# A change to a kernel

A Trainium2 kernel in Tile. Each change is traced through the code before it is run; then its result is given, and at the end why.

## The inputs

From the reference program:

~~~python
D_MODEL = 1024
BATCH = 1
SEQ = 1024
DEPTH = 2
DEC_BATCH = 8
DEC_SEQ = 8
PAST_LEN = 1024
PAGE_SIZE = 128
N_MIXERS = 2
N_HEADS = 16
N_KV_HEADS = 4
HEAD_DIM = 64
Q_PER_KV = N_HEADS // N_KV_HEADS
WINDOW = 128
BLOCK = 128
ROT_DIM = HEAD_DIM // 4
ROPE_THETA = 500000.0
CHUNK = 128
SGU_GROUPS = 4
D_SGU = 2 * D_MODEL
SGU_GROUP_DIM = D_SGU // SGU_GROUPS
D_FF = 2816
CONV_W = 3
N_ATTN_LAYERS = (DEPTH + 1) // 2
N_SGU_LAYERS = DEPTH // 2
QKV_DIM = (N_HEADS + 2 * N_KV_HEADS) * HEAD_DIM
EPS = 1e-6
kernel_name = 'hybrid_swa_sink_sgu_convffn_step'
_drawn_inputs = setup_inputs
def setup_inputs(seed: int = 0) -> dict:
    key = jax.random.key(seed)
    ks = jax.random.split(key, 32)
    f32 = jnp.float32
    def nrm(k, shape, scale):
        return jax.random.normal(k, shape, f32) * scale
    cache_win = min(WINDOW, PAST_LEN)
    return {
        'x_prompt': nrm(ks[0], (BATCH, SEQ, D_MODEL), 1.0),
        'x_sample': nrm(ks[1], (DEC_BATCH, DEC_SEQ, D_MODEL), 1.0),
        'c_prompt': nrm(ks[2], (BATCH, D_MODEL), 1.0),
        'c_sample': nrm(ks[3], (DEC_BATCH, D_MODEL), 1.0),
        'cache_k': nrm(ks[4], (N_ATTN_LAYERS, DEC_BATCH, cache_win, N_KV_HEADS, HEAD_DIM), 1.0),
        'cache_v': nrm(ks[5], (N_ATTN_LAYERS, DEC_BATCH, cache_win, N_KV_HEADS, HEAD_DIM), 1.0),
        'state_conv': nrm(ks[6], (DEPTH, DEC_BATCH, CONV_W - 1, 2 * D_FF), 1.0),
        'w_ada': nrm(ks[7], (DEPTH, D_MODEL, 6 * D_MODEL), 0.5 * D_MODEL ** -0.5),
        'b_ada': nrm(ks[8], (DEPTH, 6 * D_MODEL), 0.02),
        'norm_mix': 1.0 + nrm(ks[9], (DEPTH, D_MODEL), 0.05),
        'norm_ffn': 1.0 + nrm(ks[10], (DEPTH, D_MODEL), 0.05),
        'w_qkv': nrm(ks[11], (N_ATTN_LAYERS, D_MODEL, QKV_DIM), D_MODEL ** -0.5),
        'b_qkv': nrm(ks[12], (N_ATTN_LAYERS, QKV_DIM), 0.02),
        'attn_sink': nrm(ks[13], (N_ATTN_LAYERS, N_HEADS), 0.5),
        'w_o': nrm(ks[14], (N_ATTN_LAYERS, N_HEADS * HEAD_DIM, D_MODEL), (N_HEADS * HEAD_DIM) ** -0.5),
        'w_sgu_in': nrm(ks[15], (N_SGU_LAYERS, D_MODEL, 2 * D_SGU), D_MODEL ** -0.5),
        'b_sgu_in': nrm(ks[16], (N_SGU_LAYERS, 2 * D_SGU), 0.02),
        'sgu_ln_g': 1.0 + nrm(ks[17], (N_SGU_LAYERS, D_SGU), 0.05),
        'sgu_ln_b': nrm(ks[18], (N_SGU_LAYERS, D_SGU), 0.02),
        'w_spatial': nrm(ks[19], (N_SGU_LAYERS, SGU_GROUPS, CHUNK, CHUNK), CHUNK ** -0.5),
        'b_spatial': 1.0 + nrm(ks[20], (N_SGU_LAYERS, SGU_GROUPS, CHUNK), 0.1),
        'w_sgu_out': nrm(ks[21], (N_SGU_LAYERS, D_SGU, D_MODEL), D_SGU ** -0.5),
        'w_up': nrm(ks[22], (DEPTH, D_MODEL, 2 * D_FF), D_MODEL ** -0.5),
        'conv_w': nrm(ks[23], (DEPTH, CONV_W, 2 * D_FF), CONV_W ** -0.5),
        'conv_b': nrm(ks[24], (DEPTH, 2 * D_FF), 0.02),
        'w_down': nrm(ks[25], (DEPTH, D_FF, D_MODEL), D_FF ** -0.5),
        'norm_final': 1.0 + nrm(ks[26], (D_MODEL,), 0.05),
    }
def setup_inputs(seed=0):
    import zlib
    import numpy as np
    out = dict(_drawn_inputs(seed))
    spreads = {}
    factors = {'b_qkv': 2.98,
     'attn_sink': 8.0,
     'b_sgu_in': 2.678,
     'sgu_ln_b': 2.847,
     'b_spatial': 2.727,
     'conv_b': 6.922}
    for name, (base, spread) in spreads.items():
        noise = np.random.default_rng([zlib.crc32(name.encode()), seed]).standard_normal(out[name].shape)
        drawn = base * np.exp(spread * noise) if base else spread * noise
        out[name] = __import__('jax').numpy.asarray(drawn.astype(out[name].dtype))
    for name, factor in factors.items():
        out[name] = (out[name] * factor).astype(out[name].dtype)
    return out
~~~

## The kernel

This version passes the check below. Parts that the changes do not touch are left out, as marked.

~~~python
from contextlib import ExitStack
import numpy as np
import concourse.bacc as bacc
import concourse.bass as bass
import concourse.tile as tile
from concourse import mybir
from concourse.bass_utils import run_bass_kernel_spmd
F32 = mybir.dt.float32
F32R = mybir.dt.float32r
AF = mybir.ActivationFunctionType
ALU = mybir.AluOpType
AX = mybir.AxisListType
PSUM = bass.MemoryType.PSUM
DRAM = bass.MemoryType.DRAM
D, SEQ, NB, NT = 1024, 1024, 8, 8
T = SEQ + NB * NT
DFF, DSGU = 2816, 2048
NJ, NS = DFF // 128, DSGU // 128
EPS = 1e-6
NEG = -1e30
CH = ((0, 384), (384, 384), (768, 320))
FF_BLOCKS = [4, 4, 4, 4, 2, 4]
SG_BLOCKS = [4, 4, 4, 4]
NSLOT = 37
VLAST = 3
VW = (2, 3)
FRA, FRB = 1, 2
CHF = ((0, 416), (416, 416), (832, 256))
# ... lines 29 to 35 stand in the diff
SH1, SC1, G1, SH2, SC2, G2 = range(6)
ORD = (0, 2, 1, 3, 4, 6, 5, 7)
def head_order():
    o = []
    for s in range(2):
        for p in range(4):
            o += [8 * s + p, 8 * s + 4 + p]
    return o
def ada_fill(i):
    n = 4 * (len(FF_BLOCKS) - 1)
    return range(48 * i // n, 48 * (i + 1) // n)
def start_order():
    o = []
    for q in range(4):
        o += [("A", q, 0), ("A", q, 1), ("x", q), ("W", q)]
    return o + [("S", i) for i in range(4)] + [("x", 8)] + [("S", i) for i in range(4, 8)] + [("x", 4), ("x", 5)]
START = start_order()
def plan():
    u = []
    for e in START:
        if e[0] == "A":
            u += [(("adaq", e[1], e[2]), 1024)]
        elif e[0] == "S":
            u += [(("ada", 0, SH1, e[1]), 1024)]
        elif e[0] == "W":
            u += [(("qkv", 2, e[1]), 1024)]
    for n in (0, 1):
        u += [(("qkv", n, kp), 1024) for kp in range(4)]
# ... lines 64 to 75 left out
    def ffn(l):
        r = []
        for j in range(NJ):
            if j < NCV:
                r += [(("up", l, j), 1024), (("up", l, NJ + j), 1024)]
# ... lines 81 to 91 left out
def lay_weights(inp):
# ... lines 93 to 98 left out
    up = np.asarray(inp["w_up"])
# ... lines 100 to 116 left out
    for key, _ in plan():
# ... lines 118 to 131 left out
        elif k == "up":
            a = mtile(up[key[1]], key[2])
        elif k in ("ua", "ub"):
            if key[1] == 2:
                a = mblock(sin, (key[2], key[2] + 1), k == "ub")
            else:
                a = mblock(up[key[1]], (key[2], NJ + key[2]), k == "ub")
# ... lines 139 to 142 left out
        parts.append(np.ascontiguousarray(a).reshape(-1))
# ... lines 144 to 156 left out
def lay_inputs(inp):
# ... lines 158 to 199 left out
    r["tri"] = (i[:, None] <= i[None, :]).astype(f32)
# ... lines 201 to 223 left out
class Stream:
# ... lines 225 to 247 left out
    def split(s):
# ... lines 249 to 261 left out
        early = key[0] == "up" and key[2] % NJ == 0
# ... lines 263 to 268 left out
        if key[0] in ("qkv", "sguv", "up"):
            eng = nc.vector
        elif key[0] == "up":
# ... lines 272 to 283 left out
    def take(s, kind):
        i = s.nu
        s.nu += 1
        while s.ns <= i:
            s.split()
        key, c = s.units[i]
        assert key[0] == kind, (key, kind)
        return (key,) + s.hl.pop(i)
HP = 200
def build(nc, tc, a, ctx):
    V, A, G, PE, SP = nc.vector, nc.scalar, nc.gpsimd, nc.tensor, nc.sync
    hand = ExitStack()
    hand.enter_context(tc.manual_schedule())
    cp = ctx.enter_context(tc.tile_pool(name="const", bufs=1))
    sp = ctx.enter_context(tc.tile_pool(name="slots", bufs=NSLOT))
# ... lines 299 to 302 left out
    pp = ctx.enter_context(tc.tile_pool(name="ps", bufs=8, space=PSUM))
    ws = Stream(nc, a["wts"], rp, wp)
    def bank(name="b"):
        return pp.tile([128, 512], F32, name=name, tag="b")
    def banks(n, name="b"):
        return [bank(name) for _ in range(n)]
    def slot(shape, dt=F32, name="s"):
# ... lines 310 to 317 left out
    ws.first = lambda: slot([128, 1024], name="raw0")
    ws.parts = lambda: slot([128, 1024], F32R, name="whl")
# ... lines 320 to 340 left out
    def cv(name, l=None, n=None):
        o = CST_OFF[name]
        if l is None:
# ... lines 344 to 354 left out
    A.activation(first_sqrt, ones[:, 0:1], AF.Sqrt)
# ... lines 356 to 368 left out
    def ada_unit(un=None):
        (_, l, part, k), w, _ = un or ws.take("ada")
# ... lines 371 to 380 left out
        def copy():
            sb.append(slot([128, 256], name="adasb"))
# ... lines 383 to 386 left out
        def add():
# ... lines 388 to 392 left out
            if part in (SC1, SC2):
                nm = cv("norm_mix" if part == SC1 else "norm_ffn", l, 8)(0, 8)
                V.scalar_tensor_tensor(m, m, 1.0, nm.unsqueeze(2).broadcast_to([128, 8, 9]),
                                       op0=ALU.add, op1=ALU.mult)
        pend.append([copy, select, add])
    def bc_t(m, k=None):
        if k is None:
# ... lines 400 to 403 left out
    def rstd_a(ss, w, pool):
        ps = bank("rs")
        cols = [(i, min(128, w - i * 128)) for i in range((w + 127) // 128)]
        for i, n in cols:
            mm(ps[:n, 384 + i:385 + i], ss[:, i * 128:i * 128 + n], ones[:, 0:1], True, True)
# ... lines 409 to 411 left out
        while k < len(cols):
# ... lines 413 to 416 left out
            A.activation(r[:n, k:e], ps[:n, 384 + k:384 + e], AF.Sqrt, scale=1.0 / D, bias=EPS)
            V.reciprocal(r[:n, k:e], r[:n, k:e])
# ... lines 419 to 423 left out
        ps, dg, cols, w = st
# ... lines 425 to 427 left out
    def token_rstd(ss, w, pool):
        return rstd_b(rstd_a(ss, w, pool))
    def acc():
        return banks(3, "acc")
# ... lines 432 to 435 left out
    def mm3(o, w, xh, xl, chunks, k, nk):
        wh, wl = w
        for wt, xt, z in ((wh, xh, 0), (wh, xl, 1), (wl, xh, 2)):
            for c in chunks:
                mm(o(c), wt, part(xt, c), k == 0 and z == 0, k == nk - 1 and z == 2)
    def add_gated(m, ps, g, chunks):
        with tc.high_priority(offset=HP):
            add_gated_(m, ps, g, chunks)
    def add_gated_(m, ps, g, chunks):
        gp = g[:, m, 8:9]
        for c, p in zip(chunks, ps):
            w = 384 if c < 2 else 256
            xv = x[m][:, CH[c][0]:CH[c][0] + w]
            V.scalar_tensor_tensor(xv, p[:, 0:w], gp, xv, op0=ALU.mult, op1=ALU.add)
            if c == 2:
                t = sm.tile([128, 8, 8], F32, name="gs", tag="gs")
                V.tensor_mul(t, v88(p[:, 256:320]), bc_t(g, m))
                V.tensor_add(v88(xs[:, m, :]), v88(xs[:, m, :]), t)
    with ExitStack() as p1:
        cp1 = p1.enter_context(tc.tile_pool(name="c1", bufs=1))
        sm = p1.enter_context(tc.tile_pool(name="sm1", bufs=2))
        kS = cp1.tile([128, 2, 64], F32, name="kS")
        def wt(t):
            return 128 if t < 8 else 64
        rs = cp1.tile([128, 9], F32, name="rs")
        sst = {}
        def pre_a(t):
            w = wt(t)
            sq = slot([128, 8, w], name="sq")
            G.tensor_mul(sq, u[t], u[t])
            sst[t] = sq
        def pre_r(t):
            w = wt(t)
            sq = sst[t]
            ss = sm.tile([128, 128], F32, name="ss", tag="ss", bufs=1)
            V.reduce_sum(ss[:, :w], sq.rearrange("p k t -> p t k"), axis=AX.X)
            sst[t] = ss
        def pre_b(t, ps):
            mm(ps[:wt(t), t:t + 1], sst.pop(t)[:, :wt(t)], ones[:, 0:1], True, True)
        def pre_c(ps, t0, t1):
            n = wt(t0)
            A.activation(rs[:n, t0:t1], ps[:n, t0:t1], AF.Sqrt, scale=1.0 / D, bias=EPS)
            V.reciprocal(rs[:n, t0:t1], rs[:n, t0:t1])
        sink = cp1.tile([128, 16], F32, name="sink")
        sink_s = cp1.tile([64, 2], F32, name="sink_s")
        nsink = cp1.tile([128, 16], F32, name="nsink")
        nsink_s = cp1.tile([64, 2], F32, name="nsink_s")
        bm = cp1.tile([32, 4], F32, name="bm")
        brow = {}
        def bias_row(n):
            brow[n] = slot([128, 1024], name=f"brow{n}")
            SP.dma_start(brow[n][:, 0:512], a["bqkv"][0:1, n * 512:n * 512 + 512].broadcast_to([128, 512]))
        rope = slot([128, 9, 32], name="rope")
        mask = cp1.tile([128, 256], F32, name="mask")
        hT, shsb = {}, {}
        def shift_copy(n, ps):
            shsb[n] = slot([128, 512], name="shsb")
            A.copy(shsb[n][64:66, :], ps[64:66, :])
        def shift_row(n):
            pt = bank("shr")
            mm(pt, ones[64:66, :], shsb.pop(n)[64:66, :], True, True)
            V.tensor_add(brow[n][:, 512:1024], pt, brow[n][:, 0:512])
        def h_new(t):
            if t < 8:
                hT[t] = slot([128, 8, 128], F32R, name="hhi"), slot([128, 8, 128], F32R, name="hlo")
            else:
                hs = slot([128, 1040], F32R, name="hs")
                hT[t] = hs[:, 0:528].rearrange("p (k c) -> p k c", c=66), hs[:, 528:1040].rearrange("p (k c) -> p k c", c=64)
        def h_pair(t, k0, k1):
# ... lines 505 to 507 left out
            for k in range(k0, k1):
                V.scalar_tensor_tensor(hT[t][1][:, k, :], u[t][:, k, :], sc[:, k, 8:9],
                                       hT[t][0][:, k, :].bitcast(F32), op0=ALU.mult, op1=ALU.subtract)
# ... lines 511 to 524 left out
        def qkv_mm(ps, t, un, kp):
            hi, lo = hT[t]
            wh, wl = (q.rearrange("p (k n) -> p k n", n=512) for q in un[kp][1:])
# ... lines 528 to 532 left out
                mm(o, hi[:, k, :], wl[:, kk, :], False, k == 7)
        NPRE = 6
        un2, yb, todo, done = [], {}, {}, []
        mods[0, SC1] = mp.tile([128, 8, 9], F32, name="mod", tag="m")
        def later(r, f):
            todo.setdefault(r, []).append(f)
        def scale_unit(q, half, w):
            if half == 0:
                ada_ps["q"] = bank("adaq")
            wv = w.rearrange("p (k n) -> p k n", n=256)
            for kk in range(4):
                mm(ada_ps["q"][kk * 32:kk * 32 + 32, 0:256], cp32[:, 4 * half + kk, :], wv[:, kk, :], half == 0, half == 1)
        def scale_copy():
            ada_ps["sb"] = slot([128, 256], name="adasb")
            A.copy(ada_ps["sb"], ada_ps["q"][:, 0:256])
        def scale_select():
            for i in range(2):
                mm(ada_ps["q"][:, i * 9:i * 9 + 9], ada_ps["sb"][:, i * 128:i * 128 + 128], sel, True, True)
        def scale_add(q):
            ap = ada_ps["q"]
            m = mods[0, SC1][:, 2 * q:2 * q + 2, :]
            b = cv("b_ada", 0, 48)(SC1 * 8 + 2 * q, 2).unsqueeze(2).broadcast_to([128, 2, 9])
            V.tensor_add(m, ap[:, 0:18].rearrange("p (k c) -> p k c", c=9), b)
            nm = cv("norm_mix", 0, 8)(2 * q, 2).unsqueeze(2).broadcast_to([128, 2, 9])
            V.scalar_tensor_tensor(m, m, 1.0, nm, op0=ALU.add, op1=ALU.mult)
        ev = {e: i for i, e in enumerate(START)}
        lag = [2, 3, 3, 3]
        work = sorted((max(ev["x", t], ev["A", q, 1] + lag[q] + 1, ev["W", q]) + 1, q, t)
# ... lines 561 to 567 stand in the diff
        ready = []
        r = 0
        last = max(e for e, q in enumerate(START) if q[0] == "S")
        def sample_mm():
            ps = bank("y")
# ... lines 573 to 579 stand in the diff
        later(last + 7, lambda: h_pair(NPRE, 4, 8))
        later(last + 6, lambda: pre_a(NPRE))
        later(last + 9, lambda: pre_r(NPRE))
        while r < len(START) or work or ready or todo:
            load(r + 4)
            if r == len(START) - 6:
                bias_row(2)
                SP.dma_start(rope, a["rope"])
            if r == len(START) - 4:
                for t in range(NPRE, 8):
                    load_x(t)
# ... lines 591 to 597 stand in the diff
                    later(r + 6, lambda: sample_scale(sst.pop("s8")))
            elif e[0] == "A":
                ws.split()
                _, w, _ = ws.take("adaq")
                later(r + 1, lambda q=e[1], h=e[2], w=w: scale_unit(q, h, w))
                if e[2] == 1:
                    later(r + lag[e[1]] - 1, scale_copy)
            elif e[0] == "W":
                ws.split()
                un2.append(ws.take("qkv"))
            elif e[0] == "S":
                ws.split()
                un_s = ws.take("ada")
                later(r + 2, lambda u_=un_s: ada_unit(u_))
                if e[1] == 7:
                    later(r + 4, lambda: stage(0))
                    later(r + 5, lambda: (stage(1), stage(2)))
            for f in todo.pop(r, ()):
                f()
            if ready:
                q, t = ready.pop(0)
                if t not in yb:
                    yb[t] = bank("y")
                qkv_mm(yb[t], t, un2, q)
            if work and work[0][0] <= r:
                _, q, t = work.pop(0)
                if t not in hT:
                    h_new(t)
                h_pair(t, 2 * q, 2 * q + 2)
                ready.append((q, t))
# ... lines 628 to 633 left out
        def tok_evac(n, t, ps):
            M = 128 if t < 8 else 64
            yt = slot([128, 768], name="y")
            y = yt[:, 0:512]
            if t < 8:
                V.scalar_tensor_tensor(y, ps, rs[:, t:t + 1], brow[n][:, 512:1024], op0=ALU.mult, op1=ALU.add)
# ... lines 640 to 642 left out
            yv = y[:M, :nh * 64].rearrange("p (h d) -> p h d", d=64)
            ra, rb = (yt[:, o:o + 128].rearrange("p (h d) -> p h d", d=16) for o in (512, 640))
            def tb(o, w):
                return rope[:M, t, o:o + w].unsqueeze(1).broadcast_to([M, nh, w])
            G.tensor_mul(ra[:M, :nh], yv[:, :, 0:16], tb(0, 16))
            G.tensor_mul(rb[:M, :nh, 0:8], yv[:, :, 8:16], tb(16, 8))
            G.tensor_mul(rb[:M, :nh, 8:16], yv[:, :, 0:8], tb(24, 8))
            G.tensor_add(yv[:, :, 0:16], ra[:M, :nh], rb[:M, :nh])
            return y
        def tok_tr(n, t, y):
            M = wt(t)
            tv = bank("tp").rearrange("p (i m) -> p i m", m=128)
            for i in range(2 if n == 2 else 4):
                PE.transpose(tv[:, i, :M], y[:M, i * 128:i * 128 + 128], ident[:M, :M])
# ... lines 657 to 693 left out
        def sm_max(it, R, w0, w, ns, sk, wd, mk):
# ... lines 695 to 702 left out
            V.scalar_tensor_tensor(nm, mx, -0.125, ns, op0=ALU.mult, op1=ALU.min)
            V.tensor_add(es, nm, sk)
        def sm_exp(it, wd):
            w0, w, R = it.cols
            mx, nm, su, es, r = (it.st[:R, i, :] for i in range(5))
            for h in range(4):
                p = it.P[:R, h, w0:w0 + w]
                A.activation(p, p, AF.Exp, bias=nm[:, h:h + 1], scale=0.125, accum_out=su[:, h:h + 1])
            A.activation(es, es, AF.Exp)
        def sm_div(it):
# ... lines 713 to 715 left out
            V.reciprocal(r, r)
            for h in range(4):
                p = it.P[:R, h, w0:w0 + w]
                G.tensor_scalar(p, p, r[:, h:h + 1], 1.0, op0=ALU.mult, op1=ALU.mult)
        class Prompt(Item):
# ... lines 721 to 728 left out
            def stS(i):
                i.ps = banks(2, "sc")
# ... lines 731 to 747 left out
            def stT(i):
                i.tp = banks(2, "tp")
# ... lines 750 to 774 left out
        class Sample(Item):
# ... lines 776 to 798 left out
            def stS(i):
                i.ps = banks(2, "sc")
# ... lines 801 to 814 left out
            def stT(i):
                i.tp = banks(2, "tp")
# ... lines 817 to 858 left out
        def proj(i, z):
# ... lines 860 to 862 left out
            if c == 0 and m % 2 == 0:
                wo["w"] = ws.take("out")[1:]
# ... lines 865 to 871 left out
            through.append((m, c, ps))
# ... lines 873 to 876 left out
        def proj_x(m):
            xm = slot([128, SEQ], name=f"x{m}")
            SP.dma_start(xm, a["xT"][:, m, 0:SEQ])
            x.append(xm)
        def at_(i):
            def at(k):
                return items[i - k] if 0 <= i - k < NI else None
            if at(-3) is not None and isinstance(at(-3), Sample):
# ... lines 885 to 906 left out
            if at(-2) is not None and isinstance(at(-2), Sample):
# ... lines 908 to 912 left out
            if ADA0 <= i < ADA0 + 7:
# ... lines 914 to 916 left out
                if i < ADA0 + 4:
                    pair = [ws.take("ada") for _ in range(2)]
                    for un in pair:
                        ada_unit(un)
# ... lines 921 to 937 left out
        steps = [(2, t) for t in range(NPRE, 8)] + [(n, t) for n in (0, 1) for t in (8, 0, 1, 2, 3, 4, 5, 6, 7)]
        yps = [(2, 8, yb.pop(8))] + [(2, t, yb.pop(t)) for t in range(NPRE)]
# ... lines 940 to 943 left out
        def rest(t):
# ... lines 945 to 947 left out
            pre_r(t)
        for n, t in steps + 3 * [(None, None)]:
            if n in (0, 1):
                if t == 8:
                    ws.ahead(4)
                    un = [ws.take("qkv") for _ in range(4)]
# ... lines 954 to 959 left out
            for _ in range(2 if len(yps) > 1 else 1):
                if yps:
                    ys.append(yps[0][:2] + (tok_evac(*yps.pop(0)),))
            if n is not None:
                ps = bank("y")
                for kp in range(4):
                    qkv_mm(ps, t, un2 if n == 2 else un, kp)
# ... lines 967 to 971 left out
                yps.append((n, t, ps))
            if n == 2:
                rps = bank("rps")
                pre_b(t, rps)
                pre_c(rps, t, t + 1)
# ... lines 977 to 980 left out
            if n is None or len(ys) > 1:
                for _ in range(2 if len(ys) > 3 else 1):
                    if ys:
                        trs.append(tok_tr(*ys.pop(0)))
# ... lines 985 to 992 left out
            if n == 2 and t == 7:
                G.tensor_scalar(nsink, sink, -1.0, 1.0, op0=ALU.mult, op1=ALU.mult)
                G.tensor_scalar(nsink_s, sink_s, -1.0, 1.0, op0=ALU.mult, op1=ALU.mult)
            if n == 0 and t == 3:
                bias_row(1)
            if n == 1:
                del hT[t]
# ... lines 1000 to 1003 left out
        while yps or ys or trs:
            while trs:
                tok_copy(*trs.pop(0))
            if ys:
                trs.append(tok_tr(*ys.pop(0)))
            if yps:
                ys.append(yps[0][:2] + (tok_evac(*yps.pop(0)),))
# ... lines 1011 to 1018 left out
        for p in range(4):
            del oTh[p], oTl[p]
# ... lines 1021 to 1023 left out
    def out_units():
        r = []
        for mg in range(4):
            key, hi, lo = ws.take("out")
            for mi in range(2):
# ... lines 1029 to 1031 left out
                r.append(f)
        return r
    def proj_block(gh, gl, g, extra):
        nk = len(gh)
        for m in range(8):
            if m % 2 == 0:
                key, hi, lo = ws.take("out")
# ... lines 1039 to 1046 left out
    class Norm:
        def __init__(s):
            s.ss, s.rs, s.xg = {}, {}, {}
        def sq(s, c, m):
# ... lines 1051 to 1062 left out
            if m == 0 or m == 7 and c == 2:
                s.ss[c, m] = q
            else:
                G.tensor_add(s.ss[c, 0][:, :w], s.ss[c, 0][:, :w], q[:, :w])
        def rstd_a(s, c):
            w = CHF[c][1]
            ps, sums = banks(2, "rs")
            cols = [(i, min(128, w - i * 128)) for i in range((w + 127) // 128)]
            ss = [s.ss.pop((c, m)) for m in (0, 7) if (c, m) in s.ss]
            for i, n in cols:
                for j, q in enumerate(ss):
                    mm(sums[:n, i:i + 1], q[:, i * 128:i * 128 + n], ones[:, 0:1], j == 0, j == len(ss) - 1)
            r = sm.tile([128, 4], F32, name="rc", tag="rc")
            dg = slot([128, 512], name="dg")
            for n, i0, i1 in ((128, 0, w // 128), (w % 128, w // 128, len(cols))):
                if n:
                    A.activation(r[:n, i0:i1], sums[:n, i0:i1], AF.Sqrt, scale=1.0 / D, bias=EPS)
                    V.reciprocal(r[:n, i0:i1], r[:n, i0:i1])
# ... lines 1081 to 1088 left out
        def apply(s, c, k):
            o, w = CHF[c]
            t = slot([128, 512], name="nt")
            V.scalar_tensor_tensor(t[:, :w], x[k][:, o:o + w], cv("norm_final")(k), s.rs[c][:, :w],
                                   op0=ALU.mult, op1=ALU.mult)
# ... lines 1094 to 1102 left out
    class Norm7:
        def __init__(s, gpart, spart, paired=False):
            s.g, s.s, s.paired = gpart, spart, paired
            s.ss, s.rs = {}, {}
            s.ab, s.th, s.tl, s.tt = {}, {}, {}, {}
            s.scr = dp.tile([8, 128, SEQ], F32, name="xscr")
        def sq(s, z, m):
# ... lines 1110 to 1115 left out
            if m == 0:
                s.ss[z] = q
            else:
                (V if z or m == 7 else G).tensor_add(s.ss[z], s.ss[z], q)
        def rstd_a(s, z):
            ss = s.ss.pop(z)
            ps = banks(2, "rs")
            cols = [(h, o, n) for n, os_ in ((128, (0, 128)), (16, (256,))) for h in range(2) for o in os_]
            for i, (h, o, n) in enumerate(cols):
                mm(ps[0][:n, 300 + i:301 + i], ss[:, h, o:o + n], ones[:, 0:1], True, True)
            r = sm.tile([128, 8], F32, name="rc7", tag="rc7")
            for n, i0, i1 in ((128, 0, 4), (16, 4, 6)):
                A.activation(r[:n, i0:i1], ps[0][:n, 300 + i0:300 + i1], AF.Sqrt, scale=1.0 / D, bias=EPS)
                V.reciprocal(r[:n, i0:i1], r[:n, i0:i1])
# ... lines 1130 to 1133 left out
        def rstd_b(s, z):
            cols, dg, ps = s.part
            del s.part
# ... lines 1137 to 1152 left out
        def apply(s, z, k):
# ... lines 1154 to 1160 left out
            if z == 0:
                V.scalar_tensor_tensor(t, xh(k)[:, :, 0:272], g, r, op0=ALU.mult, op1=ALU.mult)
            else:
                V.scalar_tensor_tensor(t[:, :, 0:240], xh(k)[:, :, 272:512], g, r[:, :, 0:240], op0=ALU.mult, op1=ALU.mult)
                A.dma_start(s.scr[k], x[k])
                x[k] = None
            for h in range(2):
                w = 240 if z else 272
                hi, lo = (s.half(k, h, p)[:, z * 272:z * 272 + w] for p in range(2))
                A.activation(hi, t[:, h, 0:w], AF.Identity, bias=sh)
# ... lines 1171 to 1208 left out
        def finish(s):
# ... lines 1210 to 1216 left out
            del s.st
    class Norm4(Norm7):
        def __init__(s, gpart, spart):
            super().__init__(gpart, spart)
            s.hf, s.e = {}, {}
            s.un = s.bk = s.wait = None
        def apply(s, z, k):
# ... lines 1224 to 1229 left out
            V.scalar_tensor_tensor(v, xh(k)[:, :, 272:512] if z else xh(k)[:, :, 0:272], s.g[:, k, 8:9],
                                   s.rs[z][:, :, 0:w], op0=ALU.mult, op1=ALU.mult)
            A.activation(v, v, AF.Identity, bias=s.s[:, k, 8:9])
# ... lines 1233 to 1268 left out
        def spread(s):
# ... lines 1270 to 1276 left out
            del s.st
# ... lines 1278 to 1282 left out
        def second(s):
            for i in range(0, 8, 2):
                for k in ORD[i:i + 2]:
                    s.apply(1, k)
                    if k == ORD[i] and i:
                        yield ORD[i - 2:i]
            s.behind()
            yield ORD[6:]
# ... lines 1291 to 1294 left out
    def u_step(norm, w, z, ps, k, first, last):
        wk = [q[:, k * 128:k * 128 + 128] for q in w]
        for wl, xl in ((0, 0), (0, 1), (1, 0)):
            for h in range(2):
                mm(ps[h][:, 0:272], wk[wl], norm.at(k, h, xl, z), first and wl + xl == 0, last and wl == 1)
    def xh(m):
        return x[m].rearrange("p (h c) -> p h c", h=2)
    def add_gated7(m, ps, g, z):
        gp = g[:, m, 8:9]
        with tc.high_priority(offset=HP):
            for h in range(2):
                xv = xh(m)[:, h, z * 272:z * 272 + (240 if z else 272)]
                V.scalar_tensor_tensor(xv, ps[h][:, 0:240 if z else 272], gp, xv, op0=ALU.mult, op1=ALU.add)
# ... lines 1308 to 1313 left out
    def last_block7(gh, gl, g, norm):
# ... lines 1315 to 1317 left out
        ap = list(ORD if four else range(8))
        for z in range(2):
            for m in range(8):
                ps = banks(2, "misc")
# ... lines 1322 to 1328 left out
                norm.sq(z, m)
                if four and z == 0 and m in (2, 5):
                    ws.split()
                if z == 1:
# ... lines 1333 to 1340 left out
                    if four and m in STEPS:
                        if not norm.un:
                            norm.un = [ws.take("up")[1:] for _ in range(2)]
                            norm.bk = [banks(2, "u") for _ in range(2)]
                        for k in STEPS[m]:
                            for w, p in zip(norm.un, norm.bk):
                                u_step(norm, w, 0, p, k, k == 0, False)
# ... lines 1348 to 1353 left out
    def last_block(gh, gl, g, norm):
        nk = len(gh)
        wf = out_units()
        for c in range(3):
            o, w = CHF[c]
            for m in range(8):
# ... lines 1360 to 1364 left out
                with tc.high_priority(offset=HP):
                    xv = x[m][:, o:min(o + w, SEQ)]
                    n = min(w, SEQ - o)
                    V.scalar_tensor_tensor(xv, ps[:, 0:n], g[:, m, 8:9], xv, op0=ALU.mult, op1=ALU.add)
# ... lines 1369 to 1372 left out
                norm.sq(c, m)
# ... lines 1374 to 1385 left out
    def pair_weights():
        (_, l, j), r1, _ = ws.take("ua")
        r2 = ws.take("ub")[1]
# ... lines 1389 to 1412 left out
        del r1, r2, A11, A12, A21, A22, sa
# ... lines 1414 to 1416 left out
        del sb
        yield
    norm = Norm4(mods[0, SC2], mods[0, SH2])
# ... lines 1420 to 1422 left out
    def u_conv(norm, w, z, ps):
        for k in ORD:
            u_step(norm, w, z, ps, k, k == 0, k == 7)
    def pair(norm, W, place, prep, free):
        bk = {}
        ev = {}
        def mul(i, z):
            bk[i, z] = bank("m")
            o = bk[i, z][:, 0:272]
# ... lines 1432 to 1440 left out
        def tmp():
            return sm.tile([128, 272], F32, name="ev", tag="ev", bufs=4)
        for i in (1, 2, 4, 6, 5, 7, 3):
            for z in range(2):
                mul(i, z)
                p = bk[i, z][:, 0:272]
                if i == 1:
                    ev[0, z] = tmp()
                    A.copy(ev[0, z], p)
                    del bk[i, z]
                elif i == 2:
                    add(0, 0, z, ev[0, z], p)
                    del bk[i, z]
                elif i == 6:
                    V.tensor_add(ev[0, z], ev[0, z], p)
                    del bk[i, z]
                elif i == 5:
                    ev[1, z] = tmp()
                    V.tensor_add(ev[1, z], ev[0, z], p)
                elif i == 7:
                    V.tensor_add(ev[0, z], ev[0, z], p)
                    add(1, 1, z, ev[0, z], bk.pop((5, z)))
                    add(1, 0, z, ev.pop((0, z)), bk.pop((4, z)))
                    del bk[i, z]
                elif i == 3:
                    add(0, 1, z, ev.pop((1, z)), p)
                    del bk[i, z]
            del p
            del W[i]
# ... lines 1470 to 1508 left out
        def run(s, norm, more={}):
# ... lines 1510 to 1533 left out
    def ffn(l, norm, nxt):
        past = cp.tile([128, 44, 8, 2], F32, name="past", tag="past")
# ... lines 1536 to 1551 left out
        def conv(e, jj):
            es = e[:, 1026:1106].rearrange("p (b t) -> p b t", t=10)
            t = slot([128, 1106], name="cv")
            A.activation(t[:, 0:1104], e[:, 2:1106], AF.Identity, scale=cw(jj * 3 + 2), bias=cb(jj))
            V.scalar_tensor_tensor(t[:, 0:1104], e[:, 1:1105], cw(jj * 3 + 1), t[:, 0:1104],
                                   op0=ALU.mult, op1=ALU.add)
            V.scalar_tensor_tensor(t[:, 0:1104], e[:, 0:1104], cw(jj * 3), t[:, 0:1104],
                                   op0=ALU.mult, op1=ALU.add)
            if jj % NJ < NCV:
                A.copy(past[:, jj], es[:, :, 8:10])
                A.copy(stp[:, jj, :], e[:, 1024:1026])
            else:
                G.tensor_copy(past[:, jj], es[:, :, 8:10])
                G.tensor_copy(stp[:, jj, :], e[:, 1024:1026])
            return t
        def gate(j, tg, tu):
            A.activation(tg[:, 0:1104], tg[:, 0:1104], AF.Silu)
            sv = [q[:, 1026:1106].rearrange("p (b t) -> p b t", t=10)[:, :, 0:8] for q in (tg, tu)]
            V.tensor_mul(tg[:, 0:SEQ], tg[:, 0:SEQ], tu[:, 0:SEQ])
            V.tensor_mul(v88(tu[:, 0:64]), sv[0], sv[1])
            G.tensor_copy(tg[:, SEQ:T], tu[:, 0:64])
            A.dma_start(ps_scr[j], tg[:, 0:T])
        def evac(e, ps, z):
            for h in range(2):
                for o, f in places(e, h, z):
                    A.copy(o, f(ps[h]))
        todo = [(z, g) for z in range(2) for g in range(2)]
        taken = []
        un, bk = norm.un, norm.bk
        norm.un = norm.bk = None
# ... lines 1582 to 1608 stand in the diff
        for ks in norm.second():
            if not bk:
                bk = [banks(2, "u") for _ in range(3)]
            for k in ks:
                for n in range(3):
                    u_step(norm, un[n], 1, bk[n], k, k == 0, k == 7)
        w = un[3]
        un = None
        for g_ in range(2):
            norm.sums(*todo[0], V)
            taken.append(todo.pop(0))
            if not g_:
                norm.split(*taken.pop(0))
        ts = []
        for n in range(2 * NCV):
            jj = n % 2 * NJ + n // 2
            if n < 3:
                e, ps = es[n], bk[n]
                es[n] = bk[n] = None
            else:
                if n == 3:
                    e = es.pop()
                else:
                    w = ws.take("up")[1:]
                    ps = banks(2, "u")
                    e = ext(jj)
                    u_conv(norm, w, 0, ps)
# ... lines 1636 to 1641 left out
                ps = banks(2, "u")
                u_conv(norm, w, 1, ps)
# ... lines 1644 to 1648 left out
            del ps
            ts.append(conv(e, jj))
            del e
# ... lines 1652 to 1655 left out
            if todo and n % 2 == 0:
                norm.sums(*todo[0], V)
                taken.append(todo.pop(0))
# ... lines 1659 to 1667 left out
        for j in range(NCV, NJ):
# ... lines 1669 to 1682 left out
            del tg, tu
            W = W1
        down.g = mods[l, G2]
        nn = nxt()
        down.run(nn)
        A.dma_start(a["cvp"][l], stp)
        A.dma_start(a["cvs"][l], past.rearrange("p j b r -> p j (b r)"))
        return nn
    norm = ffn(0, norm, lambda: Norm7(None, None, paired=True))
    c4 = ctx.enter_context(tc.tile_pool(name="c4", bufs=1))
    vscr = dp.tile([4, 128, 4, 8, 128], F32, name="vscr")
    vscs = dp.tile([64, DSGU], F32, name="vscs")
    stats = c4.tile([128, 9, 4, 6], F32, name="stats")
    mv = c4.tile([128, 9, 2], F32, name="mv")
    def load_spatial():
        wsb = slot([128, 768], name="wsb")
        wsp = wsb[:, 0:512].rearrange("p (g t) -> p g t", t=128)
        SP.dma_start(wsp, a["wsp"])
        wbd = wsb[0:64, 512:768].rearrange("p (g t) -> p g t", t=64)
        SP.dma_start(wbd, a["wbd"])
        rb = slot([128, 2, 4, 128], name="rb")
        SP.dma_start(rb[:, 1].rearrange("p g t -> p (g t)"), a["bsp"].broadcast_to([128, 512]))
        tri = slot([128, 192], name="tri")
        SP.dma_start(tri[:, 0:128], a["tri"])
        SP.dma_start(tri[0:64, 128:192], a["tri_s"])
        return wsp, wbd, rb, tri
    def prep_spatial(wsp, wbd, rb, tri):
        G.tensor_mul(wsp, wsp, tri[:, 0:128].unsqueeze(1).broadcast_to([128, 4, 128]))
        G.tensor_mul(wbd, wbd, tri[0:64, 128:192].unsqueeze(1).broadcast_to([64, 4, 64]))
        ps = misc()
        mm(ps, ones, wsp.rearrange("p g t -> p (g t)"), True, True)
        A.copy(rb[:, 0].rearrange("p g t -> p (g t)"), ps)
    def ln_stats(t):
        M = 128 if t < 8 else 64
        V.bn_aggr(mv[:M, t, :], stats[:M, t].rearrange("p a b -> p (a b)"))
        A.activation(mv[:M, t, 1:2], mv[:M, t, 1:2], AF.Sqrt, bias=EPS)
        V.reciprocal(mv[:M, t, 1:2], mv[:M, t, 1:2])
        V.scalar_tensor_tensor(mv[:M, t, 0:1], mv[:M, t, 0:1], -1.0, mv[:M, t, 1:2], op0=ALU.mult, op1=ALU.mult)
    def v_done(v, t, n):
        M = 128 if t < 8 else 64
        V.bn_stats(stats[:M, t, n, :], v[:M])
        if t < 8:
            A.dma_start(vscr[n, :, :, t, :], v.rearrange("p (j c) -> p j c", c=128))
        else:
            A.dma_start(vscs[:, n * 512:n * 512 + 512], v[:64])
    def v_weights(eng):
        W = {}
        def parts(i, src):
            W[i] = [wp.tile([128, 1024], F32R, name="v7", tag="w") for _ in range(2)]
            A.copy(W[i][0], src)
            (eng if i in (1, 2, 4) else G).tensor_sub(W[i][1], src, W[i][0].bitcast(F32))
        yield W
        r11 = ws.take("vq")[1]
        parts(1, r11)
        yield
        r12 = ws.take("vq")[1]
        parts(2, r12)
        yield
        r22 = ws.take("vq")[1]
        parts(4, r22)
        yield
        r21 = ws.take("vq")[1]
        parts(0, r21)
        G.tensor_add(r22, r21, r22)
        yield
        G.tensor_sub(r21, r11, r21)
        G.tensor_sub(r11, r22, r11)
        parts(6, r11)
        yield
        G.tensor_sub(r12, r12, r11)
        del r11
        parts(5, r22)
        del r22
        yield
        parts(7, r21)
        del r21
        yield
        parts(3, r12)
        del r12
        yield
    def v_pair(n, W, bv, prep):
        ev, bk, vt = {}, {}, {}
        sps = bank("v")
        def mul(i, z):
            p = bk[i, z] = bank("v").rearrange("p (g c) -> p g c", c=256)
# ... lines 1768 to 1792 left out
        for i in (1, 2, 4, 6, 5, 7, 3):
# ... lines 1794 to 1796 left out
            for z in range(2):
# ... lines 1798 to 1808 left out
                elif i == 7:
                    V.tensor_add(a, a, p)
                    V.tensor_add(out(1, 0, z), a, bk.pop((4, z)))
                    done(0, z)
                    V.tensor_add(out(1, 1, z), a, bk.pop((5, z)))
# ... lines 1814 to 1816 left out
                if i not in (4, 5):
                    del bk[i, z]
                del p, a
# ... lines 1820 to 1823 left out
            if i == 4:
# ... lines 1825 to 1829 left out
                del sps
                A.activation(v[:64], v[:64], AF.Gelu_apprx_tanh)
                v_done(v, 8, n)
                del v
# ... lines 1834 to 1840 left out
    for n in range(min(VW)):
        bv = load_bias(n)
        ws.ahead(4)
        un = [ws.take("sguv") for _ in range(4)]
        ps = {}
        def v_mm(t, kp):
            wh, wl = (q.rearrange("p (k n) -> p k n", n=512) for q in un[kp][1:])
# ... lines 1848 to 1859 left out
        for i, t in enumerate((0, 1, 4, 5, 2, 3, 6, 7, 8)):
            M = 128 if t < 8 else 64
            if i <= 9 - VLAST:
                for kp in range(4):
                    for t_ in ((t,) if i < 9 - VLAST else (2, 3, 6, 7, 8)[5 - VLAST:]):
                        v_mm(t_, kp)
                    if i == 9 - VLAST:
                        un[kp] = None
# ... lines 1868 to 1877 left out
            V.tensor_add(v[:M], ps[t][:M], bv[:M, 0:512])
            if M == 64:
                V.tensor_add(v[:M], ps[t][64:128], v[:M])
            A.activation(v[:M], v[:M], AF.Gelu_apprx_tanh)
            v_done(v, t, n)
            del v, ps[t]
            if n == 0 and i == 1:
                norm.rstd_a(1)
            if n == 0 and i == 2:
                norm.finish()
            if n == 0 and i in (6, 8):
                norm.sums(i // 2 - 3, V)
            if n == 1 and i in (0, 3, 5):
                norm.split((0, 0, 0, 1, 0, 2)[i])
            if n == 1 and i in (1, 3):
                norm.sums(2 + i // 2, V if i == 3 else G)
        del bv, un
    for k in range(0, 8, 2):
        norm.ab[k][1] = None
    norm.split(3)
    for n in VW:
        bv = load_bias(n)
        more = []
        def prep():
            for _ in gen:
                return
            if not more:
                more.append(v_weights(G) if n < 3 else pair_weights())
                more.append(next(more[0]))
            next(more[0])
        v_pair(n, W, bv, prep)
        gen, W = more
        del bv
    for _ in range(4):
        next(gen)
    wsp, wbd, rb, tri = load_spatial()
    del norm.pair
    for t in range(9):
        ln_stats(t)
    lng, lnb, bu = cv("ln_g"), cv("ln_b"), cv("b_u")
    vj = {}
    def sgu_load(j):
        vj[j] = slot([128, 8, 128], name="vj")
        SP.dma_start(vj[j], vscr[j // 4, :, j % 4])
        vs = sm.tile([64, 128], F32, name="vs", tag="vs")
        SP.dma_start(vs, vscs[:, j * 128:j * 128 + 128])
        gb = sm.tile([64, 2, 128], F32, name="gb", tag="gb")
        SP.dma_start(gb.rearrange("p a c -> p (a c)"), a["lngb"][0:1, j * 256:j * 256 + 256].broadcast_to([64, 256]))
        vj[j] = (vj[j], vs, gb)
    def sgu_norm(j):
        v, vs, gb = vj[j]
        for t in range(8):
            A.activation(v[:, t, :], v[:, t, :], AF.Identity, scale=mv[:, t, 1:2], bias=mv[:, t, 0:1])
        G.tensor_scalar(vs, vs, mv[:64, 8, 1:2], mv[:64, 8, 0:1], op0=ALU.mult, op1=ALU.add)
        vo = sm.tile([64, 128], F32, name="vo", tag="vo", bufs=1)
        G.tensor_mul(vo, vs, gb[:, 0])
        G.tensor_add(vo, vo, gb[:, 1])
        A.dma_start(a["sgv"][:, j * 128:j * 128 + 128], vo)
    def sgu_mix(j):
        v, vs, _ = vj.pop(j)
        gi = j // 4
        ps = acc()
        for q in range(8):
            mm(ps[q // 3][:, (q % 3) * 128:(q % 3) * 128 + 128], v[:, q, :], wsp[:, gi, :], True, True)
        mm(ps[2][:, 256:320], vs, wbd[:, gi, :], True, True)
        return ps
    def sgu_gate(j, ps, uj):
        gi = j // 4
        B = sm.tile([128, 128], F32, name="B", tag="B", bufs=1)
        V.scalar_tensor_tensor(B, rb[:, 0, gi, :], lnb(j), rb[:, 1, gi, :], op0=ALU.mult, op1=ALU.add)
        p = slot([128, T], name="mixed")
        for c in range(3):
            nq = 3 if c < 2 else 2
            o = p[:, CH[c][0]:CH[c][0] + nq * 128].rearrange("p (q t) -> p q t", t=128)
            V.scalar_tensor_tensor(o, ps[c][:, 0:nq * 128].rearrange("p (q t) -> p q t", t=128), lng(j),
                                   B.unsqueeze(1).broadcast_to([128, nq, 128]), op0=ALU.mult, op1=ALU.add)
        V.scalar_tensor_tensor(v88(p[:, SEQ:T]), v88(ps[2][:, 256:320]), lng(j),
                               B[:, 0:8].unsqueeze(1).broadcast_to([128, 8, 8]), op0=ALU.mult, op1=ALU.add)
        V.tensor_mul(p, p, uj)
        A.dma_start(sscr[j], p)
    sscr = dp.tile([NS, 128, T], F32, name="sscr")
    down = Down(sscr, SG_BLOCKS, mods[1, G1], norm.scr, True, False)
    sgu_load(0)
    sgu_norm(0)
    sgu_load(1)
    for j in range(0, NS, 2):
        uj = [slot([128, T], name="uj") for _ in range(2)]
        def place(i, h, z):
            if z == 0:
                return [(uj[i][:, h * 512:h * 512 + 272], lambda p: p[:, 0:272])]
            return [(uj[i][:, h * 512 + 272:h * 512 + 512], lambda p: p[:, 0:240]),
                    (uj[i][:, SEQ + h * 32:SEQ + h * 32 + 32], lambda p: p[:, 240:272])]
        if j + 2 < NS:
            gen = pair_weights()
            W1 = next(gen)
            pair(norm, W, place, lambda: next(gen), lambda i: None)
        else:
            W1 = gen = None
            pair(norm, W, place, lambda: ws.ahead(1), down.free(norm))
        W = W1
        if tri is not None:
            prep_spatial(wsp, wbd, rb, tri)
            tri = None
        def rest(i):
            A.activation(uj[i], uj[i], AF.Gelu_apprx_tanh, bias=bu(j + i))
            pm = sgu_mix(j + i)
            sgu_gate(j + i, pm, uj[i])
            uj[i] = None
            del pm
            if j + i + 1 < NS:
                sgu_norm(j + i + 1)
            if j + i + 2 < NS:
                sgu_load(j + i + 2)
        if j + 2 < NS:
            rest(0)
            rest(1)
    norm = Norm4(mods[1, SC2], mods[1, SH2])
    down.run(norm, {LA: lambda: rest(0), LB: lambda: rest(1)})
    norm = ffn(1, norm, Norm)
    norm.finish()
def launch(inputs):
    arrays = lay_inputs(inputs)
    nc = bacc.Bacc("TRN2", target_bir_lowering=False, num_devices=1, dynamic_dma_scratch_size=1024)
    a = {n: nc.dram_tensor(n, v.shape, mybir.dt.from_np(v.dtype), kind="ExternalInput").ap() for n, v in arrays.items()}
    for n, s in OUTS.items():
        a[n] = nc.dram_tensor("o_" + n, s, F32, kind="ExternalOutput").ap()
    with tile.TileContext(nc) as tc, ExitStack() as ctx:
        build(nc, tc, a, ctx)
    return nc, arrays
def unpack(r):
    y = r["o_yT"].transpose(2, 1, 0).reshape(T, D)
    cvp = r["o_cvp"].transpose(0, 3, 2, 1).reshape(2, 1, 2, 2 * DFF)
    cvs = r["o_cvs"].reshape(2, 128, 44, 8, 2).transpose(0, 3, 4, 2, 1).reshape(2, 8, 2, 2 * DFF)
# ... lines 2011 to 2019 left out
~~~

## The check

Each version is built for the chip and then run in the instruction-level simulator with its race detector on. The run must end, and the outputs must be finite and agree with the reference within bounds. A version can fail by a data race, a semaphore race, a deadlock, NaN or inf, wrong values, a read of memory that it has not written, or a refusal by the build. The simulator fills memory that was never written with NaN and refuses most reads of bytes that still belong to an earlier tile. Tile gives a tile its slot at its first write; tiles of one tag take their slots in the order in which the code first writes them, while other ready work may be reordered; a deadlock over slots is found when the kernel is built.

## Change 1, to the kernel above

~~~diff
--- before.py
+++ after.py
@@ -29,7 +29,7 @@
 FIN = ((0, 2, 1), (2, 4, 0), (4, 6, 1), (6, 8, 0))
 LA, LB = 3, 5
 GA, GB = 2, 0
-STEPS = {4: (0, 2), 6: (1, 3)}
+STEPS = {4: (0, 2), 6: (1, 3), 7: (4, 6)}
 RA, RB, RC = 0, 1, 7
 NCV = 3
 SLOT = 1106
@@ -561,7 +561,7 @@
                       for t in range(NPRE) for q in range(4))
         rps = bank("rps")
         for t in range(NPRE):
-            later(ev["x", t] + 6, lambda t=t: pre_b(t, rps))
+            later(ev["x", t] + (6 if t < 4 else 10), lambda t=t: pre_b(t, rps))
         for q in range(4):
             later(ev["A", q, 1] + lag[q], scale_select)
             later(ev["A", q, 1] + lag[q] + 1, lambda q=q: scale_add(q))
@@ -573,7 +573,7 @@
             for kp in range(4):
                 qkv_mm(ps, 8, un2, kp)
             yb[8] = ps
-        later(ev["x", NPRE - 1] + 7, lambda: pre_c(rps, 0, NPRE))
+        later(ev["x", NPRE - 1] + 11, lambda: pre_c(rps, 0, NPRE))
         later(last + 8, h_sample)
         later(last + 10, sample_mm)
         later(last + 6, lambda: (h_new(NPRE), h_pair(NPRE, 0, 4)))
@@ -591,7 +591,7 @@
             e = START[r] if r < len(START) else (None,)
             if e[0] == "x":
                 pre_a(e[1])
-                later(r + (3 if e[1] == 8 else 4), lambda t=e[1]: pre_r(t))
+                later(r + (3 if e[1] == 8 else 4 if e[1] < 4 else 8), lambda t=e[1]: pre_r(t))
                 if e[1] == 8:
                     later(r + 4, lambda: sst.update(s8=rstd_a(sst.pop(8), 64, sm)))
                     later(r + 5, lambda: sst.update(s8=rstd_b(sst["s8"])))
@@ -1582,27 +1582,17 @@
         with tc.high_priority(offset=HP):
             norm.rstd_a(1)
             norm.samples()
-        un.append(ws.take("up")[1:])
-        bk.append(banks(2, "u"))
-        for k in ORD[:4]:
-            u_step(norm, un[2], 0, bk[2], k, k == 0, False)
-        for k in ORD[4:]:
+        for k in ORD[6:]:
             for n in range(2):
                 u_step(norm, un[n], 0, bk[n], k, False, k == 7)
         es = [ext(n * NJ) for n in range(2)]
         for n in range(2):
             evac(es[n], bk[n], 0)
-            bk[n] = None
+        bk = None
         for n in (2, 3):
-            if n == 2:
-                ps = bk[2]
-                bk = None
-                for k in ORD[4:]:
-                    u_step(norm, un[2], 0, ps, k, False, k == 7)
-            else:
-                un.append(ws.take("up")[1:])
-                ps = banks(2, "u")
-                u_conv(norm, un[n], 0, ps)
+            un.append(ws.take("up")[1:])
+            ps = banks(2, "u")
+            u_conv(norm, un[n], 0, ps)
             es.append(ext(n % 2 * NJ + 1))
             evac(es[n], ps, 0)
         ps = None
~~~

### Trace

**Step 1. The hunks.**
- Hunk 1: `STEPS` gains `7: (4, 6)`. Two more k steps go into the `norm.bk` "u" banks (tag "b") inside `last_block7`.
- Hunk 2: `pre_b` for t = 4, 5 moves from +6 to +10 rounds. It reads a tile of tag "ss" (pool `sm`, `bufs=1`) and writes bank `rps`.
- Hunk 3: `pre_c(rps, 0, NPRE)` moves from +7 to +11. It reads `rps` and writes `rs`.
- Hunk 4: `pre_r` for t = 4, 5 moves from +4 to +8. It writes tag "ss".
- Hunk 5: in `ffn`, the early `un[2]`/`bk[2]` steps go. Units 0 and 1 finish with `ORD[6:]`, and units 2 and 3 each run a whole `u_conv`.

**Step 2. Is each k covered once in hunks 1 and 5?** `ORD = (0, 2, 1, 3, 4, 6, 5, 7)`. `STEPS` now gives (0,2), (1,3), (4,6), and `ffn` gives `ORD[6:]` = (5,7). That is eight k values per unit, opening with `k == 0` and closing with `k == 7`. Units 2 and 3 get all eight from `u_conv`. No partial sum is lost or doubled.

**Step 3. Are the halves for k = 4 and 6 written by m = 7?** `second()` yields `ORD[i-2:i]` only after `apply(1, ORD[i])`, and calls `s.behind()` before its last yield, so `apply` seems to finish one k late. Whether `apply(0, 5)` or `behind()` has been called before the m = 7 step is decided in lines 1333-1340 and 1224-1268, which are left out. This stays open and carries little weight.

**Step 4. Banks and names in hunk 5.** Units 0 and 1 hold 4 banks. `rstd_a(1)` takes 2 more, where the old code then added 2 for `bk[2]`; pressure falls. `bk = None` comes after both `evac` calls, and `if not bk:` later makes three new pairs. `un` still ends with four entries, and the two "up" takes keep their order. Nothing is found here.

**Step 5. The round numbers for hunks 2 to 4.** `start_order()` gives x0 at 2, x1 at 6, x2 at 10, x3 at 14, W3 at 15, S0-S3 at 16-19, x8 at 20, S4-S7 at 21-24, x4 at 25 and x5 at 26. Hence `len(START)` = 27 and `last` = 24.

New rounds:
- `pre_r(4)` at 25+8 = 33 and `pre_r(5)` at 34
- `pre_b(4)` at 35 and `pre_b(5)` at 36
- `pre_c` at 26+11 = 37

Old rounds: 29, 30, 31, 32 and 33. Each t still runs a, r, b, and `pre_c` still follows both `pre_b` calls. The loop runs `while ... or todo`, so round 37 is reached. Values alone are in order.

**Step 6. Who else uses tag "ss" in rounds 33 to 37?** `ss = sm.tile([128, 128], F32, name="ss", tag="ss", bufs=1)` has one slot. Token tile 6 is also prepared here: `later(last + 6, lambda: pre_a(NPRE))` at 30 and `later(last + 9, lambda: pre_r(NPRE))` at 33. So `pre_r(6)` and `pre_r(4)` now share round 33.

`later` appends. `pre_r(6)` is registered before the `while` loop, while `pre_r(4)` is registered at r = 25 inside it. `for f in todo.pop(r, ())` therefore runs `pre_r(6)` first. The first writes of the tag run ss(6), ss(4), ss(5).

**Step 7. When is ss(6) last read?** Its reader is `pre_b(6)`, through `sst.pop(t)`. `later(... pre_b ...)` covers only `range(NPRE)`, t = 0..5. The printed call for t = 6 is `pre_b(t, rps)` under `if n == 2` in the `steps` loop, after the whole start loop. An unseen earlier call would have popped `sst[6]` and made this one fail, so there is none. In the old order, ss(4) and ss(5) had their readers at 31 and 32, before ss(6) was written at 33.

**Step 8. Does the old overlap show that this is harmless?** Formerly `pre_r(5)` at 30 also preceded `pre_b(4)` at 31 with one slot. There the Vector reduce waited for a TensorE read whose input ss(4) already existed, and that read waited on nothing behind the reduce. It resolved.

Now ss(4) waits for the release of ss(6). That release needs `pre_b(6)`, which stands on TensorE behind `pre_b(4)` at 35. `pre_b(4)` needs ss(4). The cycle is: reduce(4), then `pre_b(6)`, then `pre_b(4)`, then reduce(4). The build runs under `tc.manual_schedule()`, and the Trainium skill's PSUM page says matmuls start and complete in program order, so the later one cannot slip past on the chip.

**Step 9. Could a scheduler lift `pre_b(6)` ahead of `pre_b(4)`?** Check its bank. The PSUM pool has 8. At the end of the start loop `yb` holds t = 0..5 and 8, which is 7 banks, and the first `rps` is the eighth. In the first `steps` trip two evacuations are issued, for t = 8 and t = 0. The bank of t = 8 can go to the new `ps = bank("y")`.

`pre_b(6)` then needs one more bank for its new `rps`. `tok_evac` for t < 8 reads `rs[:, t:t + 1]`, which `pre_c` at 37 writes, and the old `rps` is also held until `pre_c`. `pre_c` reads columns 0..5 and so needs `pre_b(4)` and `pre_b(5)`. The bank for `pre_b(6)` thus waits on `pre_b(4)` as well, and reordering does not open the cycle.

There is a Vector block too: V stops at the reduce for t = 4, and everything behind it, the `h_pair` subtracts and reciprocals included, stops with it.

**Step 10. Other effects of hunks 2 to 4.** The `sq` tiles for t = 4 and 5 live four rounds longer, two 128x1024 slots from the 37. The total cannot be formed because parts are left out. `pre_r(8)` at 23 and its `rstd_a` at 24 do not meet the moved rounds.

**Step 11. Weighing.** The k split of hunks 1 and 5 is complete, with only the unseen apply lag open, and it lies far later in the kernel. The start schedule puts ss(6) into the single "ss" slot before ss(4), while its reader comes after the reader of ss(4) and depends on it by TensorE order and by banks. The cycle is independent of timing. The forecast is a slot deadlock, found when the kernel is built.

Verdict before the run: it deadlocks (chance of passing: 5 in 100).

### Result

The version deadlocked.

~~~text
DeadlockException: Deadlock detected!
Tile past_20177 (needed by I-20178, InstDMACopy from kernel.py::1536) is waiting for a slot of tag 'past' (without tag= or offset=, a tile's tag is its name) of pool 'const' (bufs=1); all of that tag's slots are held by past_5163.
Tile ss_595 (needed by I-596, InstTensorReduce from kernel.py::471) is waiting for a slot of tag 'ss' (without tag= or offset=, a tile's tag is its name) of pool 'sm1' (bufs=1); all of that tag's slots are held by ss_593.
If the tiles on a line above must be live at the same time, raise bufs= for their tag or give some of them another tag.
  line 2007, in kernel: nc, arrays = launch(inputs)
  line 1994, in launch: with tile.TileContext(nc) as tc, ExitStack() as ctx:
~~~

## Trying a fix

Step 6 found this fault: ss_595, the tile of reduce(4), waits for tag "ss" of sm1 (bufs=1), held by ss_593, that of `pre_r(6)`. Registered earlier for the same round 33, `pre_r(6)` wins. It needs the same four-round delay, to round 37 behind both `pre_b` calls.

~~~diff
--- before.py
+++ after.py
@@ -580,5 +580,5 @@
         later(last + 7, lambda: h_pair(NPRE, 4, 8))
         later(last + 6, lambda: pre_a(NPRE))
-        later(last + 9, lambda: pre_r(NPRE))
+        later(last + 13, lambda: pre_r(NPRE))
         while r < len(START) or work or ready or todo:
             load(r + 4)
~~~

The tag is now written as ss(4) at 33, ss(5) at 34 and ss(6) at 37, with the readers of the first two at 35 and 36. `pre_r(6)` again follows `pre_c` in one round, as before the change. The risks are sq(4), sq(5) and sq(6) live together among 37 slots, `rps` held beside seven y banks, which makes exactly eight, and the unseen apply lag behind `STEPS`. The first two seem to fit; the last weighs most. Chance of passing: 79 in 100.

The patched version passed the check.

The run confirms that moving `pre_r(6)` from round 33 to 37 cures the fault in the check, with the change's hunks all kept; the patched version was not run on a chip. The patch gives up only the early reduction of tile 6, so its `sq` tile keeps its slot four rounds longer. Whether round 35 or 36 would also do was not run. The counts of slots and banks rested partly on left-out lines, but both fitted. Another place to mend shows in the printed code, the `bufs=1` of tag "ss" in `pre_r`: the message suggests more slots or another tag, and neither was run.

## Why change 1 failed

With one slot for a tag, each new tile waits for the last read of the one before it. That read must not stand, on its own in-order engine, behind work that needs the new tile. The rule comes from the code (`bufs=1`, `manual_schedule`) and is borne out by the build. Before the change, both reduces and both reads for t = 4 and 5 fell in rounds 29 to 32, before `pre_r(6)` in round 33.

On a chip. The build stops while the instructions are being ordered, so no program exists and nothing reaches a chip.

The trace in hindsight. The forecast was right. Step 6 decided it, by recounting the rounds and finding `pre_r(6)` ahead of `pre_r(4)` in round 33; steps 7 and 8 closed the cycle. Their numbers recount correctly. Step 9 is an inference about banks that crosses left-out lines, and the message names no bank, so it remains unconfirmed. Step 3 stayed open on left-out lines. The patched version keeps `7: (4, 6)` and `for k in ORD[6:]` and passed, so that doubt is settled for the check, as is the slot total that step 10 left open.

To carry over. When a write to a one-slot tag is moved in a hand-ordered schedule, list every write and last read of that tag by round, calls registered before the loop included, and check that no last read waits for the next write, for instance through its inputs, through the slot or bank that its output needs, or by standing behind other work on its own in-order engine.
